# A change to a kernel

A Trainium2 kernel in Tile. Each change is traced through the code before it is run; then its result is given, and at the end why.

## The inputs

From the reference program:

~~~python
D_MODEL = 1024
BATCH = 1
SEQ = 512
DEPTH = 2
N_MIXERS = 2
N_RET = (DEPTH + 1) // 2
N_FOX = DEPTH // 2
D_PLE = 256
D_FF = 2816
EPS = 1e-6
RET_DK = 256
RET_HEADS = D_MODEL // RET_DK
RET_DV = 2 * RET_DK
RET_CHUNK = 128
ROPE_BASE = 10000.0
RET_IN = RET_HEADS * (2 * RET_DK + 2 * RET_DV)
FOX_DH = 64
FOX_HEADS = D_MODEL // FOX_DH
FOX_BLOCK = 128
FOX_IN = 3 * FOX_HEADS * FOX_DH + FOX_HEADS
kernel_name = "hybrid_retention_forgetting_attention_macaron"
_drawn_inputs = setup_inputs
def setup_inputs(seed: int = 0) -> dict:
    key = jax.random.key(seed)
    ks = jax.random.split(key, 14)
    f32 = jnp.float32
    nrm = lambda k, shape, fan: jax.random.normal(k, shape, f32) * (fan ** -0.5)
    return {
        "x": jax.random.normal(ks[0], (BATCH, SEQ, D_MODEL), f32),
        "p": jax.random.normal(ks[1], (DEPTH, BATCH, SEQ, D_PLE), f32),
        "norm_w": 1.0 + 0.02 * jax.random.normal(ks[2], (DEPTH, 4, D_MODEL), f32),
        "ffn_w_in": nrm(ks[3], (DEPTH, 2, D_MODEL, 2 * D_FF), D_MODEL),
        "ffn_w_out": nrm(ks[4], (DEPTH, 2, D_FF, D_MODEL), D_FF),
        "ret_w_in": nrm(ks[5], (N_RET, D_MODEL, RET_IN), D_MODEL),
        "ret_gn_w": 1.0 + 0.02 * jax.random.normal(ks[6], (N_RET, RET_HEADS, RET_DV), f32),
        "ret_w_out": nrm(ks[7], (N_RET, RET_HEADS * RET_DV, D_MODEL), RET_HEADS * RET_DV),
        "fox_w_in": nrm(ks[8], (N_FOX, D_MODEL, FOX_IN), D_MODEL),
        "fox_b_f": jax.random.uniform(ks[9], (N_FOX, FOX_HEADS), f32, 1.0, 4.0),
        "fox_w_out": nrm(ks[10], (N_FOX, D_MODEL, D_MODEL), D_MODEL),
        "ple_w_proj": nrm(ks[11], (DEPTH, D_PLE, D_MODEL), D_PLE),
        "ple_w_gate": nrm(ks[12], (DEPTH, D_MODEL, D_MODEL), D_MODEL),
        "final_norm_w": 1.0 + 0.02 * jax.random.normal(ks[13], (D_MODEL,), f32),
    }
def setup_inputs(seed=0):
    import zlib
    import numpy as np
    out = dict(_drawn_inputs(seed))
    spreads = {}
    factors = {}
    for name, (base, spread) in spreads.items():
        noise = np.random.default_rng([zlib.crc32(name.encode()), seed]).standard_normal(out[name].shape)
        drawn = base * np.exp(spread * noise) if base else spread * noise
        out[name] = __import__('jax').numpy.asarray(drawn.astype(out[name].dtype))
    for name, factor in factors.items():
        out[name] = (out[name] * factor).astype(out[name].dtype)
    return out
~~~

## The kernel

This version passes the check below.

~~~python
import math
from contextlib import ExitStack
import numpy as np
import concourse.bass as bass
import concourse.tile as tile
from concourse import mybir
from concourse._compat import with_exitstack
from concourse.masks import make_identity
F32 = mybir.dt.float32
F32R = mybir.dt.float32r
AF = mybir.ActivationFunctionType
ALU = mybir.AluOpType
AX = mybir.AxisListType
P = 128
S = 512
D = 1024
KB = D // P
NT = S // P
DFF = 2816
NF = DFF // P
EPS = 1e-6
RH = 4
FH = 16
LOOKAHEAD = 3
KEPT = 6
class Weights:
    def __init__(self, nc, raw_pool, split_pool):
        self.nc, self.raw_pool, self.split_pool = nc, raw_pool, split_pool
        self.plan, self.ready, self.used = [], [], 0
        self.low = nc.vector
        self.limit = None
    def emit(self, upto):
        nc = self.nc
        while len(self.ready) < min(upto, self.limit):
            src = self.plan[len(self.ready)]
            n = src.shape[1]
            raw = self.raw_pool.tile([P, 1024], F32, name="wraw")
            hi = self.split_pool.tile([P, 1024], F32R, name="whi")
            lo = self.split_pool.tile([P, 1024], F32R, name="wlo")
            nc.sync.dma_start(out=raw[:, :n], in_=src)
            nc.scalar.copy(hi[:, :n], raw[:, :n])
            self.low.tensor_tensor(
                out=lo[:, :n], in0=raw[:, :n], in1=hi[:, :n].bitcast(F32), op=ALU.subtract
            )
            self.ready.append((hi, lo))
    def emit_parts(self, count, width):
        nc = self.nc
        tiles = [
            (
                self.raw_pool.tile([P, 1024], F32, name="wraw"),
                self.split_pool.tile([P, 1024], F32R, name="whi"),
                self.split_pool.tile([P, 1024], F32R, name="wlo"),
            )
            for _ in range(count)
        ]
        for c in range(0, 1024, width):
            cs = slice(c, c + width)
            for src, (raw, hi, lo) in zip(self.plan, tiles):
                nc.sync.dma_start(out=raw[:, cs], in_=src[:, cs])
                nc.vector.tensor_copy(hi[:, cs], raw[:, cs])
                nc.vector.tensor_tensor(
                    out=lo[:, cs], in0=raw[:, cs], in1=hi[:, cs].bitcast(F32), op=ALU.subtract
                )
            yield
        self.ready += [(hi, lo) for _, hi, lo in tiles]
    def take(self, src):
        assert self.plan[self.used] is src
        self.emit(self.used + 1 + LOOKAHEAD)
        self.used += 1
        return self.ready[self.used - 1]
@with_exitstack
def trunk(ctx, tc, a):
    nc = tc.nc
    ctx.enter_context(tc.manual_schedule(engines={mybir.EngineType.PE}))
    const = ctx.enter_context(tc.tile_pool(name="const", bufs=1))
    hpool = ctx.enter_context(tc.tile_pool(name="hpool", bufs=1))
    hnpool = ctx.enter_context(tc.tile_pool(name="hnpool", bufs=KB))
    wraw = ctx.enter_context(tc.tile_pool(name="wraw", bufs=3))
    wsplit = ctx.enter_context(tc.tile_pool(name="wsplit", bufs=LOOKAHEAD + 1))
    tmp = ctx.enter_context(tc.tile_pool(name="tmp", bufs=7))
    stat = ctx.enter_context(tc.tile_pool(name="stat", bufs=1))
    psum = ctx.enter_context(tc.tile_pool(name="psum", bufs=8, space=bass.MemoryType.PSUM))
    dram = ctx.enter_context(tc.tile_pool(name="dram", bufs=1, space=bass.MemoryType.DRAM))
    W = Weights(nc, wraw, wsplit)
    ffn_src = []
    for i in range(4):
        ins = [(a["ffn_w_in"][i, m], a["ffn_w_in"][i, NF + m]) for m in range(NF)]
        outs = [
            [a["ffn_w_out"][i, m][:, k0 * P : k1 * P] for k0, k1 in ((0, 8), (8, 16), (16, 22))]
            for m in range(KB)
        ]
        ffn_src.append((ins, outs))
    ret_qk = [[a["ret_qk"][c] for c in (2 * h, 2 * h + 1, 8 + 2 * h, 9 + 2 * h)] for h in range(RH)]
    ret_v = [[a["ret_v"][h][:, c * 1024 : (c + 1) * 1024] for c in range(4)] for h in range(RH)]
    ret_g = [[a["ret_g"][4 * h + c] for c in range(4)] for h in range(RH)]
    ret_o = [[a["ret_o"][h, c] for c in range(4)] for h in range(RH)]
    fox_qk = [[a["fox_qk"][8 + p], a["fox_qk"][p]] for p in range(8)]
    fox_v = [[a["fox_v"][h][:, c * 1024 : (c + 1) * 1024] for c in range(4)] for h in range(2)]
    fox_o = [[a["fox_o"][h, c] for c in range(4)] for h in range(2)]
    ple_g = [[a["ple_gate"][l, m] for m in range(KB)] for l in range(2)]
    ple_p = [[a["ple_proj"][l, c] for c in range(2)] for l in range(2)]
    def plan_ffn(i):
        for g, u in ffn_src[i][0]:
            W.plan += [g, u]
        for cs in ffn_src[i][1]:
            W.plan += cs
    def plan_ple(l):
        for m in range(KB):
            if m % 4 == 0:
                W.plan.append(ple_p[l][m // 4])
            W.plan.append(ple_g[l][m])
    plan_ffn(0)
    for h in range(RH):
        W.plan += ret_qk[h] + ret_v[h]
        if 0 < h < RH - 1:
            W.plan += ret_o[h - 1]
        W.plan += ret_g[h]
    W.plan += ret_o[RH - 2] + ret_o[RH - 1]
    plan_ffn(1)
    plan_ple(0)
    plan_ffn(2)
    W.plan.append(a["fox_f"])
    W.plan += fox_v[0]
    for p in range(8):
        W.plan += fox_qk[p]
        if p == 5:
            W.plan += fox_v[1]
    W.plan += fox_o[0] + fox_o[1]
    plan_ffn(3)
    plan_ple(1)
    W.limit = len(W.plan) - KEPT
    h = [hpool.tile([P, S], F32, name=f"h{b}") for b in range(KB)]
    small = const.tile([P, 89], F32, name="small")
    nc.scalar.dma_start(out=small, in_=a["small"])
    nw = lambda n: small[:, n * 8 : n * 8 + 8]
    fw = small[:, 64:72]
    gnw = small[:, 72:88]
    bf = small[0:FH, 88:89]
    xv = a["xT"].rearrange("(b p) t -> b p t", p=P)
    for b in range(KB):
        nc.scalar.dma_start(out=h[b], in_=xv[b])
    ones = const.tile([P, P], F32, name="ones")
    nc.vector.memset(ones, 1.0)
    ones_r = const.tile([P, P], F32R, name="ones_r")
    nc.vector.memset(ones_r.bitcast(F32), 1.0)
    ident = const.tile([P, P], F32, name="ident")
    make_identity(nc, ident)
    def bank():
        return psum.tile([P, S], F32, name="bank")
    def temp(dtype=F32):
        return tmp.tile([P, S], dtype, name="tmp")
    def split(src, hi, lo, scale=None):
        if scale is None:
            nc.scalar.copy(hi, src)
            nc.vector.tensor_tensor(out=lo, in0=src, in1=hi.bitcast(F32), op=ALU.subtract)
        else:
            nc.scalar.activation(hi, src, AF.Identity, scale=scale)
            nc.vector.scalar_tensor_tensor(
                out=lo, in0=src, scalar=scale, in1=hi.bitcast(F32), op0=ALU.mult, op1=ALU.subtract
            )
    def mm3(out, wh, wl, xh, xl, first, last):
        nc.tensor.matmul(out, wh, xh, start=first, stop=False)
        nc.tensor.matmul(out, wh, xl, start=False, stop=False)
        nc.tensor.matmul(out, wl, xh, start=False, stop=last)
    def over_features(acc):
        hi, lo = temp(F32R), temp(F32R)
        split(acc, hi, lo)
        total = bank()
        nc.tensor.matmul(total, ones_r, hi, start=True, stop=False)
        nc.tensor.matmul(total, ones_r, lo, start=False, stop=True)
        return total
    class Norm:
        def __init__(self, gain):
            self.gain, self.hi, self.lo, self.acc = gain, [], [], None
        def halves(self, b):
            hi = hnpool.tile([P, S], F32R, name="hnhi")
            lo = hnpool.tile([P, S], F32R, name="hnlo")
            split(h[b], hi, lo, self.gain[:, b : b + 1])
            self.hi.append(hi)
            self.lo.append(lo)
        def square(self, b, ts_=slice(0, S)):
            if self.acc is None:
                self.acc = stat.tile([P, S], F32, name="acc")
            if b == 0:
                nc.scalar.activation(self.acc[:, ts_], h[b][:, ts_], AF.Square)
            else:
                sq = temp()[:, ts_]
                nc.scalar.activation(sq, h[b][:, ts_], AF.Square)
                nc.gpsimd.tensor_tensor(out=self.acc[:, ts_], in0=self.acc[:, ts_], in1=sq, op=ALU.add)
        def block(self, b):
            self.halves(b)
            self.square(b)
        def rows(self):
            self.r = stat.tile([P, S], F32, name="rows")
            rsqrt(self.r, over_features(self.acc), 1.0 / D)
            return self.r
        def columns(self):
            total = bank()
            for j in range(NT):
                nc.tensor.matmul(
                    total[:, 2 * j : 2 * j + 2], self.acc[:, j * P : (j + 1) * P], ones[:, 0:2],
                    start=True, stop=True,
                )
            self.c = stat.tile([P, NT], F32, name="cols")
            rsqrt(self.c, total[:, 0 : 2 * NT : 2], 1.0 / D, cols=True)
            return self.c
    def rsqrt(out, src, scale, cols=False):
        if cols:
            n = out.shape[1]
            v, t = (stat.tile([P, n], F32, name=x)[:, :] for x in ("cv", "ct"))
        else:
            v, t = temp(), temp()
        nc.vector.tensor_scalar(out=v, in0=src, scalar1=scale, scalar2=EPS, op0=ALU.mult, op1=ALU.add)
        nc.scalar.activation(t, v, AF.Sqrt)
        nc.vector.reciprocal(out, t)
        nc.vector.tensor_tensor(out=t, in0=out, in1=out, op=ALU.mult)
        nc.vector.tensor_tensor(out=t, in0=t, in1=v, op=ALU.mult)
        nc.vector.tensor_scalar(out=t, in0=t, scalar1=-0.5, scalar2=1.5, op0=ALU.mult, op1=ALU.add)
        nc.vector.tensor_tensor(out=out, in0=out, in1=t, op=ALU.mult)
    def proj(src, n):
        wh, wl = W.take(src)
        o = bank()
        for k in range(KB):
            ks = slice(k * P, (k + 1) * P)
            mm3(o, wh[:, ks], wl[:, ks], n.hi[k], n.lo[k], k == 0, k == KB - 1)
        return o
    def ffn(i, n, nxt):
        ins, outs = ffn_src[i]
        with tc.tile_pool(name=f"ffn{i}", bufs=NF, reuse_waits="tile") as pool:
            ahi, alo = [], []
            def finish(g, u):
                sg = temp()
                nc.vector.tensor_tensor(out=sg, in0=g, in1=n.r, op=ALU.mult)
                nc.scalar.activation(sg, sg, AF.Silu)
                nc.vector.tensor_tensor(out=sg, in0=u, in1=sg, op=ALU.mult)
                hi = pool.tile([P, S], F32R, name="ahi")
                lo = pool.tile([P, S], F32R, name="alo")
                split(sg, hi, lo)
                ahi.append(hi)
                alo.append(lo)
            held = None
            for m, (gs, us) in enumerate(ins):
                if i == 0 and m == 0:
                    (gh, gl), (uh, ul) = W.take(gs), W.take(us)
                    g, u = bank(), bank()
                    for k in range(KB):
                        ks = slice(k * P, (k + 1) * P)
                        mm3(g, gh[:, ks], gl[:, ks], n.hi[k], n.lo[k], k == 0, k == KB - 1)
                        mm3(u, uh[:, ks], ul[:, ks], n.hi[k], n.lo[k], k == 0, k == KB - 1)
                else:
                    g = proj(gs, n)
                    u = proj(us, n)
                if m == 0:
                    n.rows()
                else:
                    finish(*held)
                held = (g, u)
            finish(*held)
            for m, cs in enumerate(outs):
                o = bank()
                k = 0
                for c in cs:
                    wh, wl = W.take(c)
                    for j in range(c.shape[1] // P):
                        js = slice(j * P, (j + 1) * P)
                        mm3(o, wh[:, js], wl[:, js], ahi[k], alo[k], k == 0, k == NF - 1)
                        k += 1
                t1 = temp()
                nc.vector.scalar_tensor_tensor(
                    out=t1, in0=o, scalar=0.5, in1=n.r, op0=ALU.mult, op1=ALU.mult
                )
                nc.vector.tensor_tensor(out=h[m], in0=h[m], in1=t1, op=ALU.add)
                nxt.block(m)
    def out_part(srcs, yhi, ylo, nxt, chunks=range(4)):
        for c in chunks:
            wh, wl = W.take(srcs[c])
            for j in range(2):
                m = 2 * c + j
                o = bank()
                for k in range(4):
                    ks = slice((4 * j + k) * P, (4 * j + k + 1) * P)
                    mm3(o, wh[:, ks], wl[:, ks], yhi[k], ylo[k], k == 0, k == 3)
                nc.vector.tensor_tensor(out=h[m], in0=o, in1=h[m], op=ALU.add)
                if nxt is not None:
                    nxt.block(m)
    def v_part(srcs, n):
        os = [bank() for _ in range(NT)]
        for c in range(4):
            wh, wl = W.take(srcs[c])
            for j in range(2):
                k = 2 * c + j
                js = slice(j * S, (j + 1) * S)
                for t in range(NT):
                    ts_ = slice(t * P, (t + 1) * P)
                    xh, xl = n.hi[k][:, ts_], n.lo[k][:, ts_]
                    nc.tensor.matmul(os[t], xh, wh[:, js], start=k == 0, stop=False)
                    nc.tensor.matmul(os[t], xh, wl[:, js], start=False, stop=False)
                    nc.tensor.matmul(os[t], xl, wh[:, js], start=False, stop=k == KB - 1)
        return os
    def retention(n, nxt):
        with tc.tile_pool(name="ret", bufs=1, reuse_waits="tile") as pool:
            cs = pool.tile([P, S], F32, name="cos")
            sn = pool.tile([P, S], F32, name="sin")
            nc.sync.dma_start(out=cs, in_=a["rot"][0])
            nc.sync.dma_start(out=sn, in_=a["rot"][1])
            rk2 = pool.tile([P, NT], F32, name="rk2")
            def rotate(x1, x2):
                out = []
                for s, (p, q, op) in enumerate(((cs, sn, ALU.subtract), (sn, cs, ALU.add))):
                    t1, t2 = temp(), temp()
                    nc.vector.tensor_tensor(out=t1, in0=x1, in1=p, op=ALU.mult)
                    nc.vector.tensor_tensor(out=t2, in0=x2, in1=q, op=ALU.mult)
                    nc.vector.tensor_tensor(out=t1, in0=t1, in1=t2, op=op)
                    hi = pool.tile([P, S], F32R, name="qkhi", bufs=4)
                    lo = pool.tile([P, S], F32R, name="qklo", bufs=4)
                    split(t1, hi, lo)
                    out.append((hi, lo))
                return out
            def squares(os):
                acc = None
                for d in range(4):
                    sq = temp()
                    nc.scalar.activation(sq, os[d], AF.Square)
                    if acc is None:
                        acc = sq
                    else:
                        nc.gpsimd.tensor_tensor(out=acc, in0=acc, in1=sq, op=ALU.add)
                return acc
            def head_scale(acc):
                total = over_features(acc)
                r2 = temp()
                nc.vector.tensor_tensor(out=r2, in0=total, in1=n.r, op=ALU.mult)
                nc.vector.tensor_tensor(out=r2, in0=r2, in1=n.r, op=ALU.mult)
                rn = pool.tile([P, S], F32, name="rn")
                rsqrt(rn, r2, 1.0 / S)
                nc.vector.tensor_tensor(out=rn, in0=rn, in1=n.r, op=ALU.mult)
                return rn
            y = None
            for hd in range(RH):
                dk = pool.tile([P, S], F32, name="decay", bufs=2)
                nc.sync.dma_start(out=dk, in_=a["decay"][hd])
                q1 = proj(ret_qk[hd][0], n)
                q2 = proj(ret_qk[hd][1], n)
                if hd == 0:
                    n.rows()
                    n.columns()
                    nc.vector.tensor_tensor(out=rk2, in0=n.c, in1=n.c, op=ALU.mult)
                q = rotate(q1, q2)
                k1 = proj(ret_qk[hd][2], n)
                k2 = proj(ret_qk[hd][3], n)
                kk = rotate(k1, k2)
                vs = v_part(ret_v[hd], n)
                v = []
                for t in range(NT):
                    hi = pool.tile([P, S], F32R, name="vhi", bufs=NT)
                    lo = pool.tile([P, S], F32R, name="vlo", bufs=NT)
                    split(vs[t], hi, lo)
                    v.append((hi, lo))
                u = []
                for j in range(NT):
                    w = S - j * P
                    s = bank()
                    for b in range(2):
                        ks, qs = slice(j * P, (j + 1) * P), slice(j * P, S)
                        mm3(s[:, :w], kk[b][0][:, ks], kk[b][1][:, ks], q[b][0][:, qs], q[b][1][:, qs],
                            b == 0, b == 1)
                    t1 = temp()
                    nc.vector.scalar_tensor_tensor(
                        out=t1[:, :w], in0=s[:, :w], scalar=rk2[:, j : j + 1], in1=dk[:, :w],
                        op0=ALU.mult, op1=ALU.mult,
                    )
                    hi = pool.tile([P, w], F32R, name=f"uhi{j}")
                    lo = pool.tile([P, w], F32R, name=f"ulo{j}")
                    split(t1[:, :w], hi, lo)
                    u.append((hi, lo))
                sg = []
                def gate(c):
                    g = proj(ret_g[hd][c], n)
                    t1 = temp()
                    nc.vector.tensor_tensor(out=t1, in0=g, in1=n.r, op=ALU.mult)
                    s_ = pool.tile([P, S], F32, name="sg", bufs=4)
                    nc.scalar.activation(s_, t1, AF.Silu)
                    sg.append(s_)
                early = 0 if 0 < hd < RH - 1 else 2
                if not early:
                    out_part(ret_o[hd - 1], y[0], y[1], None)
                for c in range(early):
                    gate(c)
                os = []
                for d in range(4):
                    o = bank()
                    ds_ = slice(d * P, (d + 1) * P)
                    for j in range(NT):
                        mm3(o[:, j * P : S], v[j][0][:, ds_], v[j][1][:, ds_], u[j][0], u[j][1],
                            j == 0, j == NT - 1)
                    os.append(o)
                acc = squares(os)
                gate(early)
                rn = head_scale(acc)
                for c in range(early + 1, 4):
                    gate(c)
                if hd == RH - 1:
                    out_part(ret_o[hd - 1], y[0], y[1], None)
                y = ([], [])
                for d in range(4):
                    t1 = temp()
                    nc.vector.scalar_tensor_tensor(
                        out=t1, in0=os[d], scalar=gnw[:, 4 * hd + d : 4 * hd + d + 1], in1=rn,
                        op0=ALU.mult, op1=ALU.mult,
                    )
                    nc.vector.tensor_tensor(out=t1, in0=t1, in1=sg[d], op=ALU.mult)
                    hi = pool.tile([P, S], F32R, name="yhi", bufs=8)
                    lo = pool.tile([P, S], F32R, name="ylo", bufs=8)
                    split(t1, hi, lo)
                    y[0].append(hi)
                    y[1].append(lo)
            out_part(ret_o[RH - 1], y[0], y[1], nxt)
    def forgetting(n, nxt):
        H = 64
        with tc.tile_pool(name="fox", bufs=1, reuse_waits="tile") as pool:
            cdram = dram.tile([FH, S], F32, name="cdram")
            W.low = nc.gpsimd
            fz = proj(a["fox_f"], n)
            n.rows()
            n.columns()
            z, e, u_, l, t_ = (temp()[0:FH] for _ in range(5))
            nc.vector.tensor_tensor(out=z, in0=fz[0:FH], in1=n.r[0:FH], op=ALU.mult)
            nc.scalar.activation(e, z, AF.Abs, bias=bf)
            nc.scalar.activation(e, e, AF.Exp, scale=-1.0)
            nc.vector.tensor_scalar(out=u_, in0=e, scalar1=1.0, scalar2=None, op0=ALU.add)
            nc.scalar.activation(l, u_, AF.Ln)
            nc.vector.tensor_scalar(out=t_, in0=u_, scalar1=-1.0, scalar2=None, op0=ALU.add)
            nc.vector.tensor_tensor(out=e, in0=e, in1=t_, op=ALU.subtract)
            nc.vector.reciprocal(u_, u_)
            nc.vector.tensor_tensor(out=e, in0=e, in1=u_, op=ALU.mult)
            nc.vector.tensor_tensor(out=l, in0=l, in1=e, op=ALU.add)
            nc.vector.tensor_scalar(out=z, in0=z, scalar1=bf, scalar2=0.0, op0=ALU.add, op1=ALU.min)
            cur, new = temp()[0:FH], temp()[0:FH]
            nc.vector.tensor_tensor(out=cur, in0=z, in1=l, op=ALU.subtract)
            d = 1
            while d < S:
                nc.scalar.copy(new[:, 0:d], cur[:, 0:d])
                nc.vector.tensor_tensor(out=new[:, d:S], in0=cur[:, d:S], in1=cur[:, 0 : S - d], op=ALU.add)
                cur, new = new, cur
                d *= 2
            nc.sync.dma_start(out=cdram, in_=cur)
            def v_block(half):
                vs = v_part(fox_v[half], n)
                out = []
                for t in range(NT):
                    vt = pool.tile([P, 8, 2, H], F32R, name="vt", bufs=NT)
                    split(vs[t].rearrange("p (h d) -> p h d", h=8), vt[:, :, 0, :], vt[:, :, 1, :], n.c[:, t : t + 1])
                    out.append(vt)
                return out
            own = [slice(0, H), slice(H, P)]
            def k_part(p):
                o = proj(fox_qk[p][0], n)
                t1 = temp()
                nc.vector.tensor_tensor(out=t1, in0=o, in1=n.r, op=ALU.mult)
                klo = pool.tile([P, S], F32R, name="klo")
                khi = []
                for e in range(2):
                    kh = pool.tile([P, S], F32R, name=f"khi{e}")
                    nc.scalar.copy(kh[own[e]], t1[own[e]])
                    nc.scalar.copy(kh[own[1 - e]], t1[own[e]])
                    nc.vector.tensor_tensor(
                        out=klo[own[e]], in0=t1[own[e]], in1=kh[own[e]].bitcast(F32), op=ALU.subtract
                    )
                    khi.append(kh)
                return khi, klo
            def q_part(p):
                o = proj(fox_qk[p][1], n)
                t1 = temp()
                nc.vector.scalar_tensor_tensor(
                    out=t1, in0=o, scalar=H ** -0.5, in1=n.r, op0=ALU.mult, op1=ALU.mult
                )
                out = []
                for e in range(2):
                    q = pool.tile([P, S], F32R, name=f"q{e}")
                    nc.scalar.copy(q[own[e]], t1[own[e]])
                    nc.vector.tensor_tensor(
                        out=q[own[1 - e]], in0=t1[own[e]], in1=q[own[e]].bitcast(F32), op=ALU.subtract
                    )
                    out.append(q)
                return out
            def scores(p, q, k):
                khi, klo = k
                shared = bank()
                ps = []
                for e in range(2):
                    cb = pool.tile([P, S], F32, name="cb", bufs=2)
                    cm = pool.tile([P, S], F32, name="cm", bufs=2)
                    nc.sync.dma_start(out=cb, in_=cdram[2 * p + e : 2 * p + e + 1, :].to_broadcast([P, S]))
                    nc.gpsimd.affine_select(
                        out=cm.rearrange("p (i k) -> p i k", i=NT), in_=cb.rearrange("p (i k) -> p i k", i=NT),
                        compare_op=ALU.is_ge, fill=3.0e38, base=0, pattern=[[0, NT], [-1, P]],
                        channel_multiplier=1,
                    )
                    st = pool.tile([P, 5 * NT], F32, name=f"sm{e}")
                    two, one = bank(), bank()
                    where = {
                        0: two[:, 0:P], 1: shared[:, 2 * P * e : 2 * P * (e + 1)], 2: two[:, P:S], 3: one
                    }
                    for i in (0, 2, 1, 3):
                        w = (i + 1) * P
                        qs = slice(i * P, w)
                        nc.tensor.matmul(where[i], q[e][:, qs], khi[e][:, :w], start=True, stop=False)
                        nc.tensor.matmul(where[i], q[e][own[e], qs], klo[own[e], :w], start=False, stop=True)
                    mine = [None] * NT
                    for i in (0, 2, 1, 3):
                        w, b = (i + 1) * P, i * P
                        col = lambda c: st[:, c * NT + i : c * NT + i + 1]
                        t1 = pool.tile([P, w], F32, name=f"p{e}{i}")
                        s = where[i]
                        if i > 0:
                            nc.vector.tensor_tensor_reduce(
                                out=t1[:, :b], in0=s[:, :b], in1=cb[:, :b], scale=1.0, scalar=-3.0e38,
                                op0=ALU.subtract, op1=ALU.max, accum_out=col(0),
                            )
                        nc.vector.tensor_tensor_reduce(
                            out=t1[:, b:], in0=s[:, b:], in1=cm[:, b:w], scale=1.0,
                            scalar=col(0) if i > 0 else -3.0e38,
                            op0=ALU.subtract, op1=ALU.max, accum_out=col(1),
                        )
                        nc.vector.tensor_scalar(out=col(2), in0=col(1), scalar1=-1.0, scalar2=None, op0=ALU.mult)
                        nc.scalar.activation(t1, t1, AF.Exp, bias=col(2), accum_out=col(3))
                        nc.vector.reciprocal(col(4), col(3))
                        nc.vector.tensor_scalar(out=t1, in0=t1, scalar1=col(4), scalar2=None, op0=ALU.mult)
                        mine[i] = t1
                    ps.append(mine)
                return ps
            def turn(e, ps):
                at = {0: 0, 1: S, 3: S + 3 * P, 2: 2 * S}
                hi = pool.tile([P, 10 * P], F32R, name=f"thi{e}")
                lo = pool.tile([P, 10 * P], F32R, name=f"tlo{e}")
                for js in ((0,), (1, 3), (2,)):
                    o = bank()
                    c = 0
                    for j in js:
                        for i in range(j, NT):
                            nc.tensor.transpose(o[:, c : c + P], ps[i][:, j * P : (j + 1) * P], ident)
                            c += P
                    ts_ = slice(at[js[0]], at[js[0]] + c)
                    split(o[:, :c], hi[:, ts_], lo[:, ts_])
                return [(hi[:, at[j] : at[j] + S - j * P], lo[:, at[j] : at[j] + S - j * P]) for j in range(NT)]
            def attend(p, e, v, pt, y):
                o = bank()
                hd = 2 * (p % 4) + e
                for j in range(NT):
                    vt = v[j][:, hd, :, :].rearrange("p a d -> p (a d)")
                    nc.tensor.matmul(o[:, j * P : S], vt, pt[j][0], start=j == 0, stop=False)
                    nc.tensor.matmul(o[:, j * P : S], vt, pt[j][1], start=False, stop=j == NT - 1)
                t1 = temp()
                nc.scalar.copy(t1[0:H], o[H:P])
                nc.vector.tensor_tensor(out=y[own[e]], in0=o[0:H], in1=t1[0:H], op=ALU.add)
            yhi, ylo = [], []
            def split_y(y):
                hi = pool.tile([P, S], F32R, name="ohi", bufs=7)
                lo = pool.tile([P, S], F32R, name="olo", bufs=7)
                split(y, hi, lo)
                yhi.append(hi)
                ylo.append(lo)
            v = v_block(0)
            k = k_part(0)
            q = q_part(0)
            sm = scores(0, q, k)
            old = None
            for p in range(8):
                y = temp() if old else None
                last = p == 7
                if last:
                    out_part(fox_o[0], yhi[0:4], ylo[0:4], None, range(1))
                else:
                    k = k_part(p + 1)
                if old:
                    attend(p - 1, 0, v, old[0], y)
                new = [turn(0, sm[0])]
                if last:
                    out_part(fox_o[0], yhi[0:4], ylo[0:4], None, range(1, 2))
                else:
                    q = q_part(p + 1)
                if old:
                    attend(p - 1, 1, v, old[1], y)
                    split_y(y)
                if p == 4:
                    v = v_block(1)
                new.append(turn(1, sm[1]))
                if not last:
                    sm = scores(p + 1, q, k)
                old = new
            out_part(fox_o[0], yhi[0:4], ylo[0:4], None, range(2, 4))
            y = temp()
            for e in range(2):
                attend(7, e, v, old[e], y)
            split_y(y)
            W.low = nc.vector
            out_part(fox_o[1], yhi[4:8], ylo[4:8], nxt)
    def ple(l, n, nxt, parts=1):
        w = S // parts
        with ExitStack() as pools:
            pool = pools.enter_context(tc.tile_pool(name=f"ple{l}", bufs=1, reuse_waits="tile"))
            if parts > 1:
                W.emit(W.limit)
                W.split_pool = pools.enter_context(tc.tile_pool(name="wkept", bufs=KEPT, reuse_waits="tile"))
                W.limit = len(W.plan)
            phi, plo = [], []
            pv = a["pT"][l].rearrange("(b p) t -> b p t", p=P)
            for b in range(2):
                t1 = temp()
                nc.sync.dma_start(out=t1, in_=pv[b])
                hi = pool.tile([P, S], F32R, name=f"phi{b}")
                lo = pool.tile([P, S], F32R, name=f"plo{b}")
                split(t1, hi, lo)
                phi.append(hi)
                plo.append(lo)
            ws = {}
            def weights(src):
                if id(src) not in ws:
                    ws[id(src)] = W.take(src)
                return ws[id(src)]
            for part in range(parts):
                ts_ = slice(part * w, (part + 1) * w)
                def finish(m, g, o):
                    t1, t2 = temp()[:, :w], temp()[:, :w]
                    nc.vector.tensor_tensor(out=t1, in0=g, in1=n.r[:, ts_], op=ALU.mult)
                    nc.scalar.activation(t1, t1, AF.Sigmoid)
                    nc.vector.tensor_tensor(out=t2, in0=o, in1=t1, op=ALU.mult)
                    nc.vector.tensor_tensor(out=h[m][:, ts_], in0=h[m][:, ts_], in1=t2, op=ALU.add)
                    if parts == 1:
                        nxt.block(m)
                    else:
                        nxt.square(m, ts_)
                held = None
                for m in range(KB):
                    wp = weights(ple_p[l][m // 4])
                    wh, wl = weights(ple_g[l][m])
                    both = bank() if parts > 1 else None
                    g = both[:, :w] if parts > 1 else bank()
                    for k in range(KB):
                        ks = slice(k * P, (k + 1) * P)
                        mm3(g, wh[:, ks], wl[:, ks], n.hi[k][:, ts_], n.lo[k][:, ts_], k == 0, k == KB - 1)
                    o = both[:, w:] if parts > 1 else bank()
                    for k in range(2):
                        ks = slice(((m % 4) * 2 + k) * P, ((m % 4) * 2 + k + 1) * P)
                        mm3(o, wp[0][:, ks], wp[1][:, ks], phi[k][:, ts_], plo[k][:, ts_], k == 0, k == 1)
                    if m == 0 and part == 0:
                        n.rows()
                    if held:
                        finish(*held)
                    if m == 1 and part > 0:
                        store(nxt, slice(ts_.start - w, ts_.start))
                    held = (m, g, o)
                finish(*held)
            if parts > 1:
                store(nxt, ts_)
    def store(n, ts_):
        w = ts_.stop - ts_.start
        nb = w // P
        total = bank()
        for j in range(nb):
            nc.tensor.matmul(
                total[:, 2 * j : 2 * j + 2], n.acc[:, ts_.start + j * P : ts_.start + (j + 1) * P], ones[:, 0:2],
                start=True, stop=True,
            )
        r = stat.tile([P, nb], F32, name="last")
        rsqrt(r, total[:, 0 : 2 * nb : 2], 1.0 / D, cols=True)
        diag = temp()[:, :w]
        nc.vector.tensor_tensor(
            out=diag.rearrange("p (j t) -> p j t", j=nb), in0=ident.unsqueeze(1).to_broadcast([P, nb, P]),
            in1=r.unsqueeze(2).to_broadcast([P, nb, P]), op=ALU.mult,
        )
        rows = bank()
        nc.tensor.matmul(rows[:, :w], ones, diag, start=True, stop=True)
        ov = a["outT"].rearrange("(b p) t -> b p t", p=P)
        for b in range(KB):
            o = temp()[:, :w]
            nc.vector.scalar_tensor_tensor(
                out=o, in0=h[b][:, ts_], scalar=fw[:, b : b + 1], in1=rows[:, :w], op0=ALU.mult, op1=ALU.mult
            )
            nc.sync.dma_start(out=ov[b][:, ts_], in_=o)
    norms = [Norm(nw(i)) for i in range(8)] + [Norm(fw)]
    first = W.emit_parts(2, 2 * P)
    for b in range(KB):
        if b % 2 == 0:
            next(first)
        norms[0].halves(b)
    for _ in first:
        pass
    for b in range(KB):
        norms[0].square(b)
    ffn(0, norms[0], norms[1])
    retention(norms[1], norms[2])
    ffn(1, norms[2], norms[3])
    ple(0, norms[3], norms[4])
    ffn(2, norms[4], norms[5])
    forgetting(norms[5], norms[6])
    ffn(3, norms[6], norms[7])
    ple(1, norms[7], norms[8], parts=2)
def _constants():
    half = 128
    inv = (np.float32(10000.0) ** (-np.arange(half, dtype=np.float32) / np.float32(half))).astype(np.float32)
    ang = (np.arange(S, dtype=np.float32)[None, :] * inv[:, None]).astype(np.float32).astype(np.float64)
    rot = np.stack([np.cos(ang), np.sin(ang)]).astype(np.float32)
    lg = np.log1p(-np.exp2(-5.0 - np.arange(RH)))
    d = np.arange(S)[None, :] - np.arange(P)[:, None]
    decay = np.where(d[None] >= 0, np.exp(lg[:, None, None] * np.maximum(d, 0)[None]), 0.0) / 16.0
    return rot, decay.astype(np.float32)
def _layout(x, p, norm_w, ffn_w_in, ffn_w_out, ret_w_in, ret_gn_w, ret_w_out,
            fox_w_in, fox_b_f, fox_w_out, ple_w_proj, ple_w_gate, final_norm_w):
    c = np.ascontiguousarray
    def tiles(w):
        k, m = w.shape
        return w.reshape(k // P, P, m // P, P).transpose(2, 1, 0, 3).reshape(m // P, P, k)
    def wide(w):
        m = w.shape[1]
        return w.reshape(KB, P, m // S, S).transpose(2, 1, 0, 3).reshape(m // S, P, KB * S)
    def outp(w):
        k = w.shape[0]
        return w.reshape(k // S, 4, P, 4, 2, P).transpose(0, 3, 2, 4, 1, 5).reshape(k // S, 4, P, 1024)
    small = np.concatenate(
        [
            norm_w.reshape(8, KB, P).transpose(2, 0, 1).reshape(P, 64),
            final_norm_w.reshape(KB, P).T,
            ret_gn_w.reshape(16, P).T,
            np.concatenate([fox_b_f.reshape(FH, 1), fox_b_f.reshape(FH, 1).repeat(7, 0).reshape(-1, 1)[:P - FH]]),
        ],
        axis=1,
    )
    wi, wo = ffn_w_in.reshape(4, D, 2 * DFF), ffn_w_out.reshape(4, DFF, D)
    rw, fx = ret_w_in[0], fox_w_in[0]
    rot, decay = _constants()
    return {
        "xT": c(x[0].T),
        "pT": c(p[:, 0].transpose(0, 2, 1)),
        "small": c(small),
        "rot": rot,
        "decay": decay,
        "ffn_w_in": np.stack([tiles(wi[i]) for i in range(4)]),
        "ffn_w_out": np.stack([tiles(wo[i]) for i in range(4)]),
        "ret_qk": c(tiles(rw[:, :2048])),
        "ret_v": c(wide(rw[:, 2048:4096])),
        "ret_g": c(tiles(rw[:, 4096:])),
        "ret_o": c(outp(ret_w_out[0])),
        "fox_qk": c(tiles(fx[:, :2048])),
        "fox_v": c(wide(fx[:, 2048:3072])),
        "fox_f": c(np.tile(fx[:, 3072:], 8).reshape(KB, P, P).transpose(1, 0, 2).reshape(P, KB * P)),
        "fox_o": c(outp(fox_w_out[0])),
        "ple_gate": np.stack([tiles(ple_w_gate[i]) for i in range(2)]),
        "ple_proj": np.stack(
            [
                ple_w_proj[i].reshape(2, P, 2, 4, P).transpose(2, 1, 3, 0, 4).reshape(2, P, 1024)
                for i in range(2)
            ]
        ),
    }
def kernel(**inputs):
    import concourse.bacc as bacc
    from concourse.bass_utils import run_bass_kernel_spmd
    arrays = _layout(**{k: np.asarray(v) for k, v in inputs.items()})
    nc = bacc.Bacc("TRN2", target_bir_lowering=False, num_devices=1)
    aps = {
        k: nc.dram_tensor(f"in_{k}", v.shape, mybir.dt.from_np(v.dtype), kind="ExternalInput").ap()
        for k, v in arrays.items()
    }
    aps["outT"] = nc.dram_tensor("outT", (D, S), F32, kind="ExternalOutput").ap()
    with tile.TileContext(nc) as tc:
        trunk(tc, aps)
    r = run_bass_kernel_spmd(nc, [{f"in_{k}": v for k, v in arrays.items()}], core_ids=[0])
    return np.ascontiguousarray(r.results[0]["outT"].T).reshape(1, S, D)
~~~

## The check

Each version is built for the chip and then run in the instruction-level simulator with its race detector on. The run must end, and the outputs must be finite and agree with the reference within bounds. A version can fail by a data race, a semaphore race, a deadlock, NaN or inf, wrong values, a read of memory that it has not written, or a refusal by the build. The simulator fills memory that was never written with NaN and refuses most reads of bytes that still belong to an earlier tile. Tile gives a tile its slot at its first write; tiles of one tag take their slots in the order in which the code first writes them, while other ready work may be reordered; a deadlock over slots is found when the kernel is built.

## Change 1, to the kernel above

~~~diff
--- before.py
+++ after.py
@@ -395,9 +395,10 @@
                             j == 0, j == NT - 1)
                     os.append(o)
                 acc = squares(os)
-                gate(early)
+                for c in range(early, early + 2):
+                    gate(c)
                 rn = head_scale(acc)
-                for c in range(early + 1, 4):
+                for c in range(early + 2, 4):
                     gate(c)
                 if hd == RH - 1:
                     out_part(ret_o[hd - 1], y[0], y[1], None)
@@ -485,7 +486,16 @@
                 return out
             def scores(p, q, k):
                 khi, klo = k
-                shared = bank()
+                shared, two, one = bank(), [bank(), bank()], [bank(), bank()]
+                where = [
+                    {0: two[e][:, 0:P], 1: shared[:, 2 * P * e : 2 * P * (e + 1)], 2: two[e][:, P:S], 3: one[e]}
+                    for e in range(2)
+                ]
+                for e, i in ((0, 0), (0, 2), (0, 3), (0, 1), (1, 1), (1, 0), (1, 2), (1, 3)):
+                    w = (i + 1) * P
+                    qs = slice(i * P, w)
+                    nc.tensor.matmul(where[e][i], q[e][:, qs], khi[e][:, :w], start=True, stop=False)
+                    nc.tensor.matmul(where[e][i], q[e][own[e], qs], klo[own[e], :w], start=False, stop=True)
                 ps = []
                 for e in range(2):
                     cb = pool.tile([P, S], F32, name="cb", bufs=2)
@@ -497,21 +507,12 @@
                         channel_multiplier=1,
                     )
                     st = pool.tile([P, 5 * NT], F32, name=f"sm{e}")
-                    two, one = bank(), bank()
-                    where = {
-                        0: two[:, 0:P], 1: shared[:, 2 * P * e : 2 * P * (e + 1)], 2: two[:, P:S], 3: one
-                    }
-                    for i in (0, 2, 1, 3):
-                        w = (i + 1) * P
-                        qs = slice(i * P, w)
-                        nc.tensor.matmul(where[i], q[e][:, qs], khi[e][:, :w], start=True, stop=False)
-                        nc.tensor.matmul(where[i], q[e][own[e], qs], klo[own[e], :w], start=False, stop=True)
                     mine = [None] * NT
-                    for i in (0, 2, 1, 3):
+                    for i in (0, 2, 3, 1) if e == 0 else (1, 0, 2, 3):
                         w, b = (i + 1) * P, i * P
                         col = lambda c: st[:, c * NT + i : c * NT + i + 1]
                         t1 = pool.tile([P, w], F32, name=f"p{e}{i}")
-                        s = where[i]
+                        s = where[e][i]
                         if i > 0:
                             nc.vector.tensor_tensor_reduce(
                                 out=t1[:, :b], in0=s[:, :b], in1=cb[:, :b], scale=1.0, scalar=-3.0e38,
~~~

### Trace

**Step 1. The diff, hunk by hunk.**
- Hunk 1 (`retention`): two `gate` calls instead of one stand between `squares(os)` and `head_scale(acc)`. Touches tag `tmp` (bufs=7), tag `bank` (bufs=8), `sg` (bufs=4), the weight plan.
- Hunk 2 (`scores`): five banks are named up front; all 16 score matmuls of both heads are issued first, in order (0,0),(0,2),(0,3),(0,1),(1,1),(1,0),(1,2),(1,3).
- Hunk 3: the per-head matmul loop is removed; the softmax order becomes (0,2,3,1) for e=0 and (1,0,2,3) for e=1; `s = where[e][i]`.

**Step 2. Weight order and `sg`.** Does `assert self.plan[self.used] is src` hold? hd=0 and hd=3 (`early`=2): gates 0,1, then 2,3, then `range(4, 4)` is empty. hd=1,2 (`early`=0): gates 0,1, then 2,3. The order of `ret_g[hd]` stays 0..3, and four `sg` tiles fill four slots. `Weights.emit` takes nothing from `tmp` or `psum`.

**Step 3. Tag `tmp` in hunk 1.** Do seven slots suffice?
- `squares` writes four temps: T0 (becomes `acc`), T1..T3. Each of T1..T3 is last read by `nc.gpsimd.tensor_tensor(out=acc, in0=acc, in1=sq, ...)`, which needs nothing later.
- Two gates: T4, T5 (`t1 = temp()`), each freed by its Silu.
- `over_features`: T6 (`hi`), T7 (`lo`). T7 is the eighth. `split(acc, hi, lo)` runs `tensor_tensor(out=lo, in0=src, ...)` with `src` = T0.
- Before the change `lo` was the seventh tile; now it is seven after T0. If slots rotated strictly, T7 would wait on T0, which the same instruction reads.
- Does rotation hold? The passing `forgetting` keeps `y = temp()` alive across `q_part` (1), `attend` (1): too few to decide. In `retention`, `os` holds banks across further `bank()` calls: o0..o3, then for hd=1 g0, total, g1, g2, g3, and `os[d]` is last read afterwards. g3 is the ninth bank counted from o0, and `t1 * sg[d]` follows in code order. Under rotation g3 would need o0's slot; o0 is read by `scalar_tensor_tensor(in0=os[d])`, coded after gate 3's vector multiply of g3. It could be hoisted, since it needs only `rn` and a temp, but `tmp` first writes follow code order: its `t1` comes after gate 3's `t1`, which needs g3. That is a cycle under rotation, and this code passes. So slots come from a free pool.
- With a free pool, T7 takes a slot of T1..T5. Live tiles at that point: T0, T6, T7. Later `r2`, `v`, `t` add three while T0, T6, T7 free after the two `ones_r` matmuls. The suspicion closes.

**Step 4. Banks in hunk 1.** PE order is fixed by `manual_schedule`. Live: o0..o3 (4), then g, g, total. Each g is freed by `tensor_tensor(out=t1, in0=g, in1=n.r)`, needing only a temp written in code order. Peak 4+3 = 7 of 8. For hd=3, `out_part` follows with o0..o3 held; each of its banks is freed by the `h[m]` add. `total` waits on `acc`, built by ScalarE and GpSimd without later PE work. No cycle forms.

**Step 5. Regions in hunk 2.** Widths w = 128, 256, 384, 512 for i=0..3. `two[e][:, 0:128]` (128), `shared[:, 0:256]` or `[:, 256:512]` (256), `two[e][:, 128:512]` (384), `one[e]` (512). All match `khi[e][:, :w]`, each inside one bank of 512 fp32. `q` and `k` come complete from `q_part` and `k_part` before `scores` is called, for both e.

**Step 6. Written-bits.** The Trainium skill, "PSUM — Partial Sum Buffer", states that a first matmul clears the bits of the whole bank on the quadrants it writes but not the data, and that two groups open at once in the same bank and quadrant cannot both begin with `start=True`. Each pair here is `start=True, stop=False` directly followed by `start=False, stop=True`, and matmuls complete in program order. In `shared`, (0,1) closes before (1,1) starts; columns 0:256 keep their data. In `two[e]`, i=0 closes before i=2. The second matmul contracts 64 partitions `own[e]` but writes all 128 output partitions on columns just set, so it adds.

**Step 7. Row tiles into one bank.** The same page warns that TensorE writes from different row tiles of one tiling mode into one bank collide. New neighbours in `shared`:
- A: (0,1) full 128 rows; B: (0,1) rows 0..63; C: (1,1) full 128 rows; D: (1,1) rows 64..127.
- B and D are different row tiles writing one bank. Before, six other matmuls and cross-engine reads of `shared` stood between them. Now only C does.
- Can B and D overlap? C streams 256 columns through all rows, including those B and D use. "TensorE: Matmul & The Clock Gate" states that matmuls start and end in order and run concurrently when row groups are distinct. C shares rows with B and with D, so it is not concurrent with either by that mechanism. D accumulates on C's columns, B on A's, so those pairs are true dependencies; B against C is a partial against a full tile with common rows, at disjoint columns.
- How the race detector treats B and D with C between them, the Trainium skill does not say. This remains a possible conflict, not one shown.

**Step 8. Bank count in `scores`.** First writes: two0, one0, shared, two1, one1: five. What is still held before it? In trip p: `attend` banks free after the copy and add into `y`; `proj` banks after `t1`; `turn(1)` banks after `split` into `thi1`/`tlo1`, whose old tiles were last read by `attend(p-1, 1)`, earlier on PE. At p=4 `v_block(1)` holds four banks until splits into `vt`, whose old readers `attend(3, e)` come earlier. At p=0's prologue the same banks free without later PE work. Eight slots cover five.

**Step 9. Readers in hunk 3.** Every `where[e][i]` is written before its first read. e=0 reads `shared` last, after all PE writes in code order; Tile orders cross-engine accesses to one bank, and only VectorE reads it. `col(0)` is written and read within one i; `st` columns `c*4+i` reach 19 of 20. `p{e}{i}` has one slot; the old tile is freed by `turn(e)` transposes, earlier on PE. `cb`/`cm` bufs=2: new tiles wait on the previous call's vector reads only. `mine[i]` is indexed by i, so order does not alter values. The removed block carried no manual waits.

**Step 10. Forecast.** The `tmp` self-wait closes because slots come from a free pool; bank counts fit; accumulation groups never interleave. The riskiest new access is D into `shared` shortly after B, separated by the full-row `nc.tensor.matmul(where[e][i], q[e][:, qs], khi[e][:, :w], start=True, stop=False)`. A bank conflict there is the leading possible fault, a slot deadlock second. The version is expected to pass.

Verdict before the run: it passes the check (chance of passing: 70 in 100).

### Result

The version failed with a data race.

~~~text
PsumBankConflict: PSUM bank conflict (core 0): PE WRITE(bank_11000) and the earlier PE WRITE(bank_11000) both use PSUM bank 2, partitions 0-31, and nothing orders them: the earlier instruction is PE instruction #7020 and engine PE is only synchronized with PE instructions through #7012. PSUM collision: two Tensor Engine matmuls from different row tiles (stationary operands at SBUF partitions 0 and 64, tiling mode 64x128) write the same PSUM bank quadrant (partitions 0-127 and 0-127) without ordering. The PE array runs different row tiles of one tiling mode concurrently; on trn2 this is NRT error 1004 (PSUM_COLLISION) at 4 or more fp32 columns per matmul and silently wrong sums at 1-2 columns.
Prior Instruction I-11012 :  PE Matmult out=[dt.float32@bank_11000_set:[[512, 128], [1, 256]]] in=[dt.float32r@klo_10952_set:[[512, 64], [1, 256]], dt.float32r@q0_10994_set+128:[[512, 64], [1, 128]]] start_tensor_calc=False stop_tensor_calc=True tile_size=(64, 128) tile_position=(0, 0) 
Current Instruction I-11014 :  PE Matmult out=[dt.float32@bank_11000_set+256:[[512, 128], [1, 256]]] in=[dt.float32r@klo_10952_set+32768:[[512, 64], [1, 256]], dt.float32r@q1_10997_set+32896:[[512, 64], [1, 128]]] start_tensor_calc=False stop_tensor_calc=True tile_size=(64, 128) tile_position=(64, 0)  update:S[PE_49]+=4
~~~

## Trying a fix

Step 7 named it: B is I-11012 (`klo[own[0]]`, tile position 0), D is I-11014 (tile position 64), both in bank_11000, `shared`. PE is synchronized only through #7012, so C does not order #7020. Separate banks per head keep the early issue; a wait would undo it.

~~~diff
--- before.py
+++ after.py
@@ -487,7 +487,7 @@
             def scores(p, q, k):
                 khi, klo = k
-                shared, two, one = bank(), [bank(), bank()], [bank(), bank()]
+                shared, two, one = [bank(), bank()], [bank(), bank()], [bank(), bank()]
                 where = [
-                    {0: two[e][:, 0:P], 1: shared[:, 2 * P * e : 2 * P * (e + 1)], 2: two[e][:, P:S], 3: one[e]}
+                    {0: two[e][:, 0:P], 1: shared[e][:, 0 : 2 * P], 2: two[e][:, P:S], 3: one[e]}
                     for e in range(2)
                 ]
~~~

Every score bank now receives half-height matmuls from one head's row tile only, and a reused slot waits for the readers of its old tile. The call needs six banks instead of five, out of eight. Banks of `turn`, `attend` and the projections free without later PE work, so no slot cycle is expected. A fault later in the run that the race hid remains the smaller risk. Chance of passing: 88 in 100.

The patched version passed the check.

The run confirms that separate banks remove the conflict, and that six banks, the early issue of all 16 score matmuls and the `retention` edit build and agree with the reference; the patched version was not run on a chip. The patch cures the fault for one more bank. "a wait would undo it" is too wide: a wait on B's completion alone would hold back only D and what follows it.

## Why change 1 failed

The rule comes from the Trainium skill, "PSUM — Partial Sum Buffer": different row tiles may not use one bank at the same time, and software must synchronise them. Disjoint columns do not help.

The original kernel also shared the bank. There, head 0's `tensor_tensor_reduce` read `shared` before head 1's matmuls in code. Tile orders the accesses of two engines to one bank of a tile, so that read waited for B, and head 1's first matmul into `shared` waited for the read.

The skill reports error 1004 for such pairs at four or more columns. Whether a full-row matmul between them prevents the overlap on the chip was not run.

The trace in hindsight. Step 7 named the pair, B and D, but left it "a possible conflict, not one shown", leaning on this: "C shares rows with B and with D, so it is not concurrent with either by that mechanism." That helps only if a full-row matmul orders two row tiles. The step inferred this from the shared rows, and the race detector did not count C as an order between B and D. In-order start and end is not a wait for completion, and the rule cited in that step asks for synchronisation by software. Step 10 then named the bank conflict as the leading possible fault, gave C as what separates the two writes, and still expected a pass.

Step 9 closed with "The removed block carried no manual waits." The waits that went were generated ones: VectorE's reads of `shared` no longer stand between the two heads' writes. Step 7 had mentioned those reads without treating their loss as decisive. Step 9 also says that new `cb`/`cm` tiles wait on vector reads only; `nc.gpsimd.affine_select` reads `cb` too, a slip that played no part in this failure.

Step 7's count holds: seven matmuls stood between B and D originally, six besides C. The second fault that step 10 weighed, a slot deadlock, did not occur: the failing version built, and so did the patched version, which takes one bank more and keeps the `retention` edit.

To carry over. When matmuls are hoisted or regrouped, list for each PSUM bank the partial-row matmuls that write it, with the SBUF partitions at which their operands start. Two different row tiles of one tiling mode that write the same quadrant of a bank need separate banks, or a real wait or an explicit drain between them, and a cross-engine read that the move removes may have been that wait.
